# Modulated mixer, squared-ReLU MLP and convolution layers with RMS norms

A Trainium2 kernel in Tile, and a series of changes to it. Each change is traced through the code, then its result is given.

The kernel keeps 512 tokens of width 1024 on chip and runs a mixer with attention and a gated branch, two squared-ReLU MLPs and a convolution module between them, each behind a modulated norm. The fp32 operands of the large projections are split into a high and a low part, and `mm3` sums three matmuls per product into a PSUM bank. `Weights` streams 256-column weight tiles through two `raw` slots, cuts each in four pieces into `whi` and `wlo` or into the tiles of an `extra` entry, and counts `cut`, `used` and `freed` while the code is traced. The modulation vectors `mods` are computed on VectorE by `gemv` jobs, which `work` takes from a queue at a cost of 1.2 each between other instructions. Semaphores come from the framework's tracking of tile reads and writes in program order, and each tag's `bufs` bounds how many of its tiles are live.

## The inputs

The reference program's inputs, by name, type and shape:

~~~text
x: float32 [1, 512, 1024]
c: float32 [1, 1024]
ctx: float32 [1, 256, 1024]
c_ctx: float32 [1024]
w_mod: float32 [2, 1024, 6144]
b_mod: float32 [2, 6144]
norm_g: float32 [2, 2, 1024]
w_in: float32 [1, 1024, 2560]
w_out: float32 [1, 1024, 1024]
ln_v_g: float32 [1, 512]
w_sp: float32 [1, 4, 128, 128]
b_sp: float32 [1, 4, 128]
rpb: float32 [1, 8, 15, 31]
w_pw1: float32 [1, 1024, 2048]
b_pw1: float32 [1, 2048]
w_dw: float32 [1, 31, 1024]
b_dw: float32 [1, 1024]
ln_c_g: float32 [1, 1024]
ln_c_b: float32 [1, 1024]
w_pw2: float32 [1, 1024, 1024]
b_pw2: float32 [1, 1024]
w_ff1: float32 [2, 1024, 4096]
w_ff2: float32 [2, 4096, 1024]
final_g: float32 [1024]
~~~

## The kernel

This version passes the check below. Parts that the changes do not touch are left out, as marked.

~~~python
import math
from collections import deque
from contextlib import ExitStack
import numpy as np
import concourse.bass as bass
import concourse.tile as tile
from concourse import mybir
from concourse._compat import with_exitstack
F32 = mybir.dt.float32
F32R = mybir.dt.float32r
AF = mybir.ActivationFunctionType
ALU = mybir.AluOpType
AX = mybir.AxisListType
P = 128
D = 1024
KC = D // P
T = 512
TC = 256
H = T // 2
EPS = 1e-6
NEG = -1e30
CONV_K = 31
PAD = CONV_K // 2
VECTOR_CONV = (1, 2, 3)
V_BMOD = 0
V_NG = V_BMOD + 96
V_FG = V_NG + 32
V_LNV = V_FG + 8
V_BPW1 = V_LNV + 4
V_WDW = V_BPW1 + 16
V_BDW = V_WDW + 8 * CONV_K
V_LCG = V_BDW + 8
V_LCB = V_LCG + 8
V_BPW2 = V_LCB + 8
NV = V_BPW2 + 8
C_ID = 0
C_ANTI = C_ID + P
C_HEAD = C_ANTI + P
C_TAP = C_HEAD + 2
C_MASK = C_TAP + 32
NC_ = C_MASK + 3 * 256
KSTART = [0, 8, 24, 32]
KKIND = [0, 1, 1, 2]
SHIFT = [0, -8, -8, -16]
@with_exitstack
def body(ctx: ExitStack, tc: tile.TileContext, I: dict, out: bass.AP):
# ... lines 47 to 49 left out
    cp = ctx.enter_context(tc.tile_pool(name="consts", bufs=1))
    wp = ctx.enter_context(tc.tile_pool(name="weights", bufs=1))
    bp = ctx.enter_context(tc.tile_pool(name="blocks", bufs=1))
    pp = ctx.enter_context(tc.tile_pool(name="psum", bufs=8, space=bass.MemoryType.PSUM))
    uid = [0]
    def nm(s):
        uid[0] += 1
        return f"{s}_{uid[0]}"
    def bank():
        return pp.tile([P, 512], F32, tag="ps", name=nm("ps"))
    def blk(dt=F32, s="b"):
        return bp.tile([P, 512], dt, tag="blk", name=nm(s), bufs=18)
    def slot(dt=F32, cols=512, s="t"):
        return bp.tile([P, cols], dt, tag="tmp", name=nm(s), bufs=6)
    def small(cols=8, s="sm"):
        return bp.tile([P, cols], F32, tag="small", name=nm(s), bufs=24)
    FULL = [(0, T)]
    HALVES = [(0, H), (H, T)]
    def mm3(ps, w, a, first, last):
        pe.matmul(ps, w[0], a[0], start=first, stop=False)
        pe.matmul(ps, w[1], a[0], start=False, stop=False)
        pe.matmul(ps, w[0], a[1], start=False, stop=last)
    def split(hi, lo, src, e=None, el=None):
        (e or act.copy)(hi, src)
        (el or dve).tensor_tensor(lo, src, hi.bitcast(F32), op=ALU.subtract)
    class Pieces:
        def __init__(self, parts):
            self.parts = parts
        def __getitem__(self, at):
            _, k, c = at
            return self.parts[k // 2][:, k % 2, c]
    class Weights:
        def __init__(self, srcs):
            self.srcs = srcs
            self.raws, self.his, self.extra = {}, {}, {}
            self.loaded = self.cut = self.used = self.freed = 0
        def load(self):
            n = self.loaded
            if n >= len(self.srcs):
                return
            self.loaded += 1
            t = wp.tile([P, KC, 256], F32, tag="raw", name=nm("raw"), bufs=2)
            sync.dma_start(t, self.srcs[n].rearrange("p (k c) -> p k c", c=256))
            self.raws[n] = t
        def pieces(self, n=1, el=None):
            for _ in range(n):
                i, q = divmod(self.cut, 4)
                held = sum(t not in self.extra for t in range(self.freed, i))
                if i >= self.loaded or (held > 1 and i not in self.extra):
                    return
                if q == 0:
                    if i in self.extra:
                        parts = self.extra[i]()
                    else:
                        hl = [wp.tile([P, KC, 256], F32R, tag=t, name=nm(t), bufs=2) for t in ("whi", "wlo")]
                        parts = [[t[:, 2 * j : 2 * j + 2, :] for j in range(4)] for t in hl]
                    self.his[i] = tuple(Pieces(t) for t in parts)
                hi, lo = self.his[i]
                e = (dve, pool)[q % 2] if el == "both" else el
                split(hi.parts[q], lo.parts[q], self.raws[i][:, 2 * q : 2 * q + 2, :], el=e)
                self.cut += 1
                if q == 3:
                    del self.raws[i]
                    self.load()
        def use(self):
            i = self.used
            self.used += 1
            while self.cut < 4 * (i + 1):
                before = self.cut
                self.pieces()
                assert self.cut > before
            return self.his.pop(i)
        def free(self):
            self.freed += 1
    ff_srcs = []
    for l in range(2):
        s = [I["w_ff1"][l, i] for i in range(4)]
        for g in range(1, 4):
            f1 = [I["w_ff1"][l, 4 * g + i] for i in range(4)]
            f2 = [I["w_ff2"][l, g - 1, i] for i in range(4)]
            s += [f1[0]] + (f2 + f1[1:] if g < 3 else f2[:3] + f1[1:] + f2[3:])
        ff_srcs.append(s + [I["w_ff2"][l, 3, i] for i in range(4)])
    w_in = I["w_in"]
    W = Weights([w_in[i] for i in (4, 5, 8, 9, 6, 7, 2, 3, 0, 1)] + [I["w_out"][i] for i in range(4)]
                + ff_srcs[0] + [I["w_pw1"][i] for i in range(8)] + [I["w_pw2"][i] for i in range(4)]
                + ff_srcs[1])
    aux = deque()
    def work(us):
        while aux and us > 0:
            queue = aux[0]
            cost, go = queue.popleft()
            go()
            us -= cost
            if not queue:
                aux.popleft()
            elif len(aux) > 1:
                aux[0], aux[1] = aux[1], aux[0]
    def steps(m, w, c, acts, evac, t0=0, t1=T, ks=range(KC), every=2):
        ks = list(ks)
        ps = bank()[:, : t1 - t0]
        for n, k in enumerate(ks):
            mm3(ps, (w[0][:, k, c : c + P], w[1][:, k, c : c + P]),
                (acts[k][0][:, t0:t1], acts[k][1][:, t0:t1]), n == 0, n == len(ks) - 1)
            if n % every == every - 1 and n < len(ks) - 1:
                yield
        evac(m, ps, t0, t1)
        yield
    def run(gen):
        for _ in gen:
            pass
    def together(ms, acts, evac, t0=0, t1=T, ks=range(KC), hook=None):
        ks = list(ks)
        pss = [bank()[:, : t1 - t0] for _ in ms]
        for n, k in enumerate(ks):
            a = acts[k][0][:, t0:t1], acts[k][1][:, t0:t1]
            for (m, w, c), ps in zip(ms, pss):
                pe.matmul(ps, w[0][:, k, c : c + P], a[0], start=n == 0, stop=False)
                pe.matmul(ps, w[1][:, k, c : c + P], a[0], start=False, stop=False)
            for (m, w, c), ps in zip(ms, pss):
                pe.matmul(ps, w[0][:, k, c : c + P], a[1], start=False, stop=n == len(ks) - 1)
            if hook:
                hook(n)
        return [lambda m=m, ps=ps: evac(m, ps, t0, t1) for (m, w, c), ps in zip(ms, pss)]
    def chunk(m, w, c, acts, evac, us, ks=range(KC), t0=0, t1=T, np_=2, el=None):
        ks = list(ks)
        ps = bank()[:, : t1 - t0]
        for n, k in enumerate(ks):
            mm3(ps, (w[0][:, k, c : c + P], w[1][:, k, c : c + P]),
                (acts[k][0][:, t0:t1], acts[k][1][:, t0:t1]), n == 0, n == len(ks) - 1)
        W.pieces(np_, el)
        work(us)
        evac(m, ps, t0, t1)
    ma = ExitStack()
    mpa = ma.enter_context(tc.tile_pool(name="mixer_a", bufs=1))
    def aslot(dt=F32, s="a"):
        return mpa.tile([P, 512], dt, tag="ablk", name=nm(s), bufs=12)
    cc = slot(cols=KC * 32, s="cc").rearrange("p (k m) -> p k m", m=32)
    sync.dma_start(cc, I["cc"])
    x0 = []
    for k in range(KC):
        t = aslot(s="x0")
        x0.append(t)
        sync.dma_start(t, I["xT"][:, k, :])
    st = ExitStack()
    sp = st.enter_context(tc.tile_pool(name="start", bufs=1))
    wmA = []
    def graw():
        return wp.tile([P, 2048], F32, tag="graw", name=nm("graw"), bufs=1)
    def load_wmA(i):
        w = graw() if i == 0 else sp.tile([P, 2048], F32, name=f"wmA{i}")
        sync.dma_start(w, I["wmA"][i])
        wmA.append(w.rearrange("p (k n) -> p k n", k=2))
    vec = cp.tile([P, NV], F32, name="vec")
    sync.dma_start(vec, I["vec"])
    kon = cp.tile([P, NC_], F32, name="kon")
    sync.dma_start(kon[:, :C_MASK], I["kon"][:, :C_MASK])
    for i in range(4):
        load_wmA(i)
    W.load()
    W.load()
    for i in range(4, 8):
        load_wmA(i)
    sync.dma_start(kon[:, C_MASK:], I["kon"][:, C_MASK:])
    ctile = []
    for k in range(0, KC, 2):
        t = aslot(s="ctx")
        sync.dma_start(t.rearrange("p (a b) -> p a b", b=TC), I["ctxT"][:, k : k + 2, :])
        ctile += [t[:, :TC], t[:, TC:]]
    ident = kon[:, C_ID : C_ID + P]
    anti = kon[:, C_ANTI : C_ANTI + P]
    ones = cp.tile([P, P], F32, name="ones")
    pool.memset(ones, 1.0)
    epsc = cp.tile([P, 1], F32, name="epsc")
    pool.memset(epsc, EPS)
    expo = cp.tile([P, 2], F32, name="expo")
    pool.memset(expo, -0.5)
    eps4 = cp.tile([P, 1], F32, name="eps4")
    pool.memset(eps4, 4 * EPS)
    def vcol(base, i, n=1):
        return vec[:, base + i : base + i + n]
    def preload(func):
        act.activation(small(1, "pre"), epsc, func)
    mods = {}
    class SumSq:
        def __init__(self, e=None):
            self.acc = self.late = None
            self.e = e or dve
        def add(self, src, t0, t1):
            if self.acc is None:
                self.acc = blk(s="acc")
                self.done = 0
            if self.done < t1:
                assert self.done == t0
                self.done = t1
                act.activation(self.acc[:, t0:t1], src, AF.Square)
                return
            sq = slot(cols=t1 - t0, s="sq")
            act.activation(sq, src, AF.Square)
            self.flush()
            self.late = sq, t0, t1
        def flush(self):
            if self.late:
                sq, t0, t1 = self.late
                self.e.tensor_tensor(self.acc[:, t0:t1], self.acc[:, t0:t1], sq, op=ALU.add)
                self.late = None
        def total(self, t0, t1):
            self.flush()
            self.ps = bank()[:, : t1 - t0]
            pe.matmul(self.ps, ones, self.acc[:, t0:t1], start=True, stop=True)
        def rstd(self, t0, t1):
            r = slot(cols=t1 - t0, s="rstd")
            act.activation(r, self.ps, AF.Sqrt, bias=epsc, scale=1.0 / D)
            dve.reciprocal(r, r)
            return r
    def gain(norm, s):
        t = small(8, "gs")
        dve.scalar_tensor_tensor(t, s, 1.0, vcol(V_NG, norm * 8, 8), op0=ALU.add, op1=ALU.mult)
        return t
    def modulate(items, r, alt):
        low = None
        for k, (src, gs, sh, hi, lo) in enumerate(items):
            t = slot(cols=src.shape[-1], s="t")
            dve.scalar_tensor_tensor(t, src, gs, r, op0=ALU.mult, op1=ALU.mult)
            if alt(k):
                act.activation(t, t, AF.Identity, bias=sh)
                act.copy(hi, t)
            else:
                act.activation(hi, t, AF.Identity, bias=sh)
            if low:
                low()
            def low(t=t, sh=sh, hi=hi, lo=lo, k=k):
                if alt(k):
                    pool.tensor_tensor(lo, t, hi.bitcast(F32), op=ALU.subtract)
                else:
                    dve.scalar_tensor_tensor(lo, t, sh, hi.bitcast(F32), op0=ALU.add, op1=ALU.subtract)
            yield
        low()
        yield
    def pair(s="h"):
        return blk(F32R, s + "hi"), blk(F32R, s + "lo")
# ... lines 290 to 297 left out
    pmod = {}
    def mod_products(f, k0, k1):
        if k0 == 0:
            pmod[f] = bank()[:, :256]
        for k in range(k0, k1):
            for g in range(4):
                pe.matmul(pmod[f][32 * g : 32 * g + 32, :], sc[:, k, :],
                          wmA[4 * f + k // 2][:, k % 2, g * 256 : (g + 1) * 256],
                          start=k == 0, stop=k == KC - 1)
    def mod_columns(f):
        pm = pmod[f]
        ms = slot(cols=256, s="ms")
        act.copy(ms, pm)
        pmt = bank()[:, :256]
        for j in range(2):
            pe.transpose(pmt[:, j * P : (j + 1) * P], ms[:, j * P : (j + 1) * P], ident)
        m = cp.tile([P, 2, 2, 4], F32, name=f"modA{f}")
        gs = cp.tile([P, 2, 4], F32, name=f"gsA{f}")
        bm = vcol(V_BMOD, 0, 16).rearrange("p (s f g j) -> p f s g j", s=2, f=2, g=2)[:, f]
        for v in range(2):
            dve.tensor_tensor(
                m[:, v].rearrange("p s (g j) -> p s g j", g=2),
                pmt.rearrange("p (j s g m) -> p m s g j", j=2, s=2, g=2)[:, v], bm, op=ALU.add)
            dve.scalar_tensor_tensor(gs[:, v, :], m[:, v, 1, :], 1.0, vcol(V_NG, 4 * f, 4),
                                     op0=ALU.add, op1=ALU.mult)
        modA.append(m)
        gsA.append(gs)
    def colA(v, k):
        f, j = divmod(k, 4)
        return gsA[f][:, v, j : j + 1], modA[f][:, v, 0, j : j + 1]
    h = [pair() for _ in range(KC)]
    q0 = [bank() for _ in range(4)]
    def first_products(k0, k1):
        for k in range(k0, k1):
            for n in range(4):
                w, c = wqk[n // 2], (n % 2) * P
                mm3(q0[n], (w[0][:, k, c : c + P], w[1][:, k, c : c + P]), h[k], k == 0, k == KC - 1)
    def first_operand(f):
        return modulate([(x0[k], *colA(0, k), h[k][0], h[k][1]) for k in range(4 * f, 4 * f + 4)], r0,
                        lambda k: False)
    mod_products(0, 0, 8)
    mod_columns(0)
    mod = first_operand(0)
    next(mod)
    W.pieces(1)
    next(mod)
    W.pieces(4)
    run(mod)
    W.pieces(3)
    wqk = {0: W.use(), 1: W.use()}
    first_products(0, 3)
    mod_products(1, 0, 6)
    first_products(3, 4)
    mod_products(1, 6, 8)
    cs = SumSq(pool)
    for k in range(KC):
        cs.add(ctile[k], 0, TC)
    mod_columns(1)
    mod = first_operand(1)
    next(mod)
    cB = cp.tile([P, D], F32, name="cB")
    for i in range(2):
        pb = bank()
        for k in range(4):
            dgc = slot(cols=P, s="dgc")
            pool.tensor_scalar(dgc, ident, sc[:, 4 * i + k, 0:1], None, op0=ALU.mult)
            pe.matmul(pb[:, k * P : (k + 1) * P], ones, dgc, start=True, stop=True)
        act.copy(cB[:, i * 512 : (i + 1) * 512], pb)
    run(mod)
    st.close()
    first_products(4, 5)
    cs.total(0, TC)
    rc = cs.rstd(0, TC)
    first_products(5, 8)
    gemv_srcs = [(0, 2), (0, 3), (0, 4), (0, 5)] + [(1, q) for q in range(6)]
    for l, q in gemv_srcs:
        mods[(l, q)] = cp.tile([P, 8], F32, name=f"mod{l}{q}")
    gemv_tile = {}
    gpool = [None, 1]
    gs_ = ExitStack()
    def gemv_load(i):
        if i < 40:
            if gpool[0] and i % 2:
                t = gpool[0].tile([P, 2048], F32, tag="graw2", name=nm("graw2"), bufs=1)
            else:
                t = graw()
            sync.dma_start(t, I["wmB"][i])
            gemv_tile[i] = t
    def gemv(j):
        i, e = divmod(j, 2)
        l, q = gemv_srcs[j // 8]
        wv = gemv_tile[i][:, e * D : (e + 1) * D]
        dve.tensor_tensor_reduce(
            out=wv, in0=wv, in1=cB, scale=1.0, scalar=vcol(V_BMOD, l * 48 + q * 8 + j % 8),
            op0=ALU.mult, op1=ALU.add, accum_out=mods[(l, q)][:, j % 8 : j % 8 + 1])
        if e:
            del gemv_tile[i]
            while gpool[1] < (i + 3 if gpool[0] else i + 2):
                gemv_load(gpool[1])
                gpool[1] += 1
    def queue_gemv(j0, j1):
        jobs = [(1.2, lambda j=j: gemv(j)) for j in range(j0, j1)]
        if aux:
            aux[0].extend(jobs)
        else:
            aux.append(deque(jobs))
    mix = ExitStack()
    mp = mix.enter_context(tc.tile_pool(name="mixer", bufs=1))
    def mslot(dt=F32, s="m"):
        return mp.tile([P, 512], dt, tag="mblk", name=nm(s), bufs=14)
    def perm(t):
        return t.rearrange("p (b r c) -> p r b c", b=8, r=8)
    def tok(t):
        return t.rearrange("p (r b c) -> p r b c", b=8, r=8)
    q_s, k_s, kc_s, v_s = {}, {}, {}, {}
    def evac_qk(m, ps, t0, t1):
        kind, p_ = m
        if kind == "q":
            for e in range(2):
                t = slot(s="qt")
                act.activation(perm(t), tok(ps), AF.Copy, scale=kon[:, C_HEAD + e : C_HEAD + e + 1])
                pr = (aslot(F32R, "qh"), aslot(F32R, "ql"))
                split(pr[0], pr[1], t, dve.tensor_copy)
                q_s[2 * p_ + e] = pr
        else:
            t = slot(s="kt")
            act.copy(perm(t), tok(ps))
            pr = (mslot(F32R, "kh"), mslot(F32R, "kl"))
            split(pr[0], pr[1], t, dve.tensor_copy)
            k_s[p_] = pr
    hc = []
    for k in range(KC):
        t = mslot(F32R, "hc")
        hc.append((t[:, :TC], t[:, TC:]))
    run(modulate([(ctile[k], *colA(1, k), hc[k][0], hc[k][1]) for k in range(KC)], rc, lambda k: k % 2 == 1))
    preload(AF.Exp)
    for n in range(4):
        evac_qk(("qk"[n % 2], n // 2), q0[n], 0, T)
    def ctx_k(p_, w, c):
        ps = bank()[:, :TC]
        for k in range(KC):
            mm3(ps, (w[0][:, k, c : c + P], w[1][:, k, c : c + P]), hc[k], k == 0, k == KC - 1)
            if k == 3:
                yield
        t = mslot(F32R, "kc")
        act.copy(t[:, :TC], ps)
        dve.tensor_tensor(t[:, TC:], ps, t[:, :TC].bitcast(F32), op=ALU.subtract)
        kc_s[p_] = (t[:, :TC], t[:, TC:])
        yield
    def turn_v(m, t):
        v = mp.tile([P, 7, P], F32, tag="vtok", name=nm("vtok"), bufs=2)
        pa, pb = bank(), bank()
        for i in range(4):
            pe.transpose(pa[:, i * P : (i + 1) * P], t[:, i * P : (i + 1) * P], ident)
        for i in range(3):
            pe.transpose(pb[:, i * P : (i + 1) * P], t[:, i * P + 64 : (i + 1) * P + 64], ident)
        act.copy(v[:, 0:4, :].rearrange("p a b -> p (a b)"), pa)
        act.copy(v[:, 4:7, :].rearrange("p a b -> p (a b)"), pb[:, : 3 * P])
        v_s[m] = v
    later = deque()
    def evac_v(m, ps, t0, t1):
        t = aslot(s="vt")
        act.copy(perm(t), tok(ps))
        later.append(lambda: turn_v(m, t))
    def do_later():
        while later:
            later.popleft()()
    vc = [mp.tile([P, 512], F32, tag="vc", name=f"vc{i}", bufs=2) for i in range(2)]
    def ctx_v(i, w, n):
        ps = bank()[:, :256]
        for k in range(KC):
            hh, hl = hc[k][0][:, n * P : (n + 1) * P], hc[k][1][:, n * P : (n + 1) * P]
            pe.matmul(ps, hh, w[0][:, k, :], start=k == 0, stop=False)
            pe.matmul(ps, hl, w[0][:, k, :], start=False, stop=False)
            pe.matmul(ps, hh, w[1][:, k, :], start=False, stop=k == KC - 1)
            if k == 3:
                yield
        act.copy(vc[n][:, i * 256 : (i + 1) * 256], ps)
        yield
    def values(i):
        w = W.use()
        for e in range(2):
            yield from steps(2 * i + e, w, e * P, h, evac_v)
        yield from ctx_v(i, w, 0)
        if i == 0:
            do_later()
        yield from ctx_v(i, w, 1)
        W.free()
    def project(p_):
        w = W.use()
        yield from steps(("q", p_), w, 0, h, evac_qk)
        yield from steps(("k", p_), w, P, h, evac_qk)
        yield from ctx_k(p_, w, P)
        W.free()
    biases = mp.tile([P, 13, 256], F32, name="biases")
    pool.memset(biases[:, 12, :], 0.0)
    def load_bias(hd):
        rev = mp.tile([P, 272], F32, tag="rev", name=nm("rev"), bufs=2)
        src = I["rpb"]
        for b in range(2):
            sync.dma_start(
                rev[64 * b : 64 * b + 64, :265],
                bass.AP(src.tensor, src.offset + hd * 465 + 8 * b, [[31, 8], [1, 8], [1, 265]]))
        return rev
    def head_bias(hd, rev):
        ps = bank()
        pe.matmul(ps[:, :265], anti, rev[:, :265], start=True, stop=True)
        bt = biases[:, 3 * (hd % 4) : 3 * (hd % 4) + 3, :]
        for kind, sh in enumerate((0, -8, -16)):
            for b in range(2):
                o = 16 + sh + 16 * b
                dve.tensor_tensor(
                    bt[:, kind, 128 * b : 128 * b + 128].rearrange("p (b r c) -> p b r c", r=8, c=8),
                    ps[:, o : o + 248].rearrange("p (r w) -> p r w", w=31)[:, :, :16].rearrange(
                        "p r (b c) -> p b r c", c=8),
                    kon[:, C_MASK + kind * 256 + 128 * b : C_MASK + kind * 256 + 128 * b + 128].rearrange(
                        "p (b r c) -> p b r c", r=8, c=8),
                    op=ALU.add)
    gmv = mp.tile([P, 4, 4, 2], F32, name="gmv")
    gn, u_s = {}, {}
    def gelu2(dst, ps, n):
        t = slot(cols=n, s="gelu")
        act.activation(t, ps, AF.Square, scale=math.sqrt(0.044715))
        dve.scalar_tensor_tensor(t, t, 1.0, ps, op0=ALU.add, op1=ALU.mult)
        act.activation(t, t, AF.Tanh, scale=math.sqrt(2.0 / math.pi))
        dve.scalar_tensor_tensor(dst, t, 1.0, ps, op0=ALU.add, op1=ALU.mult)
# ... lines 524 to 544 left out
    def gate_norm():
        sd = mp.tile([P, 16], F32, name="gsd")
        act.activation(sd, gmv[:, :, :, 1].rearrange("p a b -> p (a b)"), AF.Sqrt, bias=eps4)
        dve.reciprocal(sd, sd)
        for n in range(4):
            for g in range(4):
                dve.tensor_scalar(gn[n][:, g * P : (g + 1) * P], gn[n][:, g * P : (g + 1) * P],
                                  gmv[:, n, g, 0:1], sd[:, 4 * n + g : 4 * n + g + 1],
                                  op0=ALU.subtract, op1=ALU.mult)
    def evac_u(m, ps, t0, t1):
        u_s[m] = mslot(s="u")
        gelu2(u_s[m], ps, T)
    def content(i):
        w = W.use()
        for e in range(2):
            yield from steps(2 * i + e, w, e * P, h, evac_u)
        W.free()
    units = [(p_, j) for p_ in range(4) for j in range(4)]
    sm, pts, po, yb, tot = {}, {}, {}, {}, {}
    def scores(u):
        p_, j = units[u]
        b0 = KSTART[j] // 8
        if j == 0:
            tot[p_] = mp.tile([P, 8], F32, tag="tot", name=nm("tot"), bufs=2)
# ... lines 569 to 578 left out
        for e in range(2):
            hd = 2 * p_ + e
            s = mp.tile([P, 512], F32, tag="s", name=nm("s"), bufs=4)
# ... lines 582 to 590 left out
    def turn(u):
# ... lines 592 to 595 left out
        for e in range(2):
# ... lines 597 to 600 left out
            t = mp.tile([P, 512], F32, tag="pt", name=nm("pt"), bufs=2)
# ... lines 602 to 604 left out
    def weigh(u):
# ... lines 606 to 608 left out
        b0 = KSTART[j] // 8
        i0 = b0 // 2 if b0 % 2 == 0 else 4 + b0 // 2
        for i in range(4):
            for e in range(2):
                hd = 2 * p_ + e
                lv = v_s[p_][:, i0 + i, e * 64 : e * 64 + 64] if i < 2 else vc[i - 2][:, hd * 64 : hd * 64 + 64]
                pe.matmul(po[p_][e * 64 : e * 64 + 64, j * P : (j + 1) * P], lv,
                          pts[u][e][:, i * P : (i + 1) * P], start=i == 0, stop=i == 3)
        del pts[u]
        if j == 3:
            pr = bank()
            for i in range(4):
                for e in range(2):
                    pe.matmul(pr[64 * e : 64 * e + 64, i * P : (i + 1) * P],
                              tot[p_][:, 4 * e + i : 4 * e + i + 1].to_broadcast([P, 64]), ident,
                              start=True, stop=True)
            rs = slot(s="rs")
            act.copy(rs, pr)
            b = aslot(s="yb")
            dve.tensor_tensor(tok(b), perm(po[p_]), perm(rs), op=ALU.mult)
            yb[p_] = b
    revs = {hd: load_bias(hd) for hd in range(2)}
    gemv_load(0)
    queue_gemv(0, 24)
    run(ctx_k(0, wqk[0], P))
    W.free()
    W.pieces(4)
    run(ctx_k(1, wqk[1], P))
    W.free()
    for n, _ in enumerate(values(0)):
        if n in (2, 4):
            head_bias(n // 2 - 1, revs.pop(n // 2 - 1))
        W.pieces(1)
        if n % 3 == 2:
            work(1)
    gate_in = {}
    def filling():
        yield from values(1)
        yield from project(2)
        yield from project(3)
        for name, s in (("bsp", I["b_sp"].partition_broadcast(P)), ("wsp", I["w_spT"])):
            gate_in[name] = mslot(s=name).rearrange("p (g q) -> p g q", q=P)
            sync.dma_start(gate_in[name], s)
        yield from gate(0)
        yield from gate(1)
        yield from content(0)
        yield from content(1)
    fill = filling()
    nfill = [0]
    def more(n):
        for _ in range(n):
            if next(fill, 1) is None:
                nfill[0] += 1
            W.pieces(1)
    NU = len(units)
    for u in range(NU):
# ... lines 665 to 670 left out
        if u >= 1:
            turn(u - 1)
        if p_ < 3 and j in (0, 1):
            revs[2 * p_ + 2 + j] = load_bias(2 * p_ + 2 + j)
        if p_ < 3 and j in (1, 2):
            head_bias(2 * p_ + 1 + j, revs.pop(2 * p_ + 1 + j))
        more(1)
        work(1)
        if u in (7, 11):
            later.popleft()()
        if u >= 8:
            more(1)
    weigh(NU - 2)
    turn(NU - 1)
# ... lines 685 to 689 left out
    for p_ in range(4):
        y[4 + p_] = pair(s="y")
        split(y[4 + p_][0], y[4 + p_][1], yb[p_])
    for g in range(4):
        ps = bank()
        for n in range(4):
            pe.matmul(ps[:, n * P : (n + 1) * P], gn[n][:, g * P : (g + 1) * P], gate_in["wsp"][:, g, :],
                      start=True, stop=True)
        s = slot(s="sg")
        dve.scalar_tensor_tensor(
            s.rearrange("p (n q) -> p n q", q=P), ps.rearrange("p (n q) -> p n q", q=P),
            vcol(V_LNV, g), gate_in["bsp"][:, g : g + 1, :].to_broadcast([P, 4, P]), op0=ALU.mult, op1=ALU.add)
        dve.scalar_tensor_tensor(s, s, 0.5, u_s[g], op0=ALU.mult, op1=ALU.mult)
        y[g] = pair(s="y")
        split(y[g][0], y[g][1], s)
    mix.close()
    ma.close()
    xp = ctx.enter_context(tc.tile_pool(name="stream", bufs=1))
    x = xp.tile([P, KC, T], F32, name="x")
    for i in range(2):
        sync.dma_start(x[:, 4 * i : 4 * i + 4, :], I["xT"][:, 4 * i : 4 * i + 4, :])
    def residual(gate, ss):
        def evac(m, ps, t0, t1):
            dve.scalar_tensor_tensor(x[:, m, t0:t1], ps, gate[:, m : m + 1], x[:, m, t0:t1],
                                     op0=ALU.mult, op1=ALU.add)
            if ss is not None:
                ss.add(x[:, m, t0:t1], t0, t1)
        return evac
    def norm_between(acts, evac, ss, norm, l, qs, qc, evac_next, ids, third, ks=range(KC),
                     between=lambda: None):
        (a0, a1), (b0, b1) = HALVES
        hs = [pair() for _ in range(KC)]
        W.extra[W.used + 2] = third
        w = W.use()
        for i in range(2):
            chunk(4 + i, w, i * P, acts, evac, 2, ks, np_=4, el="both")
        W.free()
        gs = gain(norm, mods[(l, qc)])
        sh = mods[(l, qs)]
        w = W.use()
        def halves(t0, t1, r):
            return modulate([(x[:, k, t0:t1], gs[:, k : k + 1], sh[:, k : k + 1],
                              hs[k][0][:, t0:t1], hs[k][1][:, t0:t1]) for k in range(KC)], r,
                            lambda k: k % 2 == 1)
        def go(gen, n=1):
            for _ in range(n):
                next(gen, None)
        chunk(6, w, 0, acts, evac, 0, ks, a0, a1, 3, "both")
        seven = together([(7, w, P)], acts, evac, a0, a1, ks)[0]
        seven()
        W.pieces(1, pool)
        box = {}
        def hook(n):
            if n == 4:
                ss.total(a0, a1)
                box["a"] = halves(a0, a1, ss.rstd(a0, a1))
        six = together([(6, w, 0)], acts, evac, b0, b1, ks, hook)[0]
        ma_ = box["a"]
        six()
        go(ma_, 2)
        seven = together([(7, w, P)], acts, evac, b0, b1, ks)[0]
        W.free()
        go(ma_, 2)
        seven()
        between()
        go(ma_)
        v0 = W.use()
        v1 = W.use()
        four = [(m, v, c) for m, v, c in zip(ids, (v0, v0, v1, v1), (0, P, 0, P))]
        def hook(n):
            if n == 2:
                ss.total(b0, b1)
                box["b"] = halves(b0, b1, ss.rstd(b0, b1))
            go(ma_)
            if n > 3:
                go(box["b"])
        ea = together(four, hs, evac_next, a0, a1, hook=hook)
        def hook(n):
            if n < 4:
                ea[n]()
            go(box["b"])
            if n > 3:
                W.pieces(1, "both")
        eb = together(four, hs, evac_next, b0, b1, hook=hook)
        W.free()
        W.free()
        for e in eb:
            e()
            W.pieces(1)
        return hs
    preload(AF.Sqrt)
    ss = SumSq()
    order = [4, 5, 6, 7, 0, 1, 2, 3]
    res = residual(mods[(0, 2)], ss)
    w0, w1 = W.use(), W.use()
    evs = together([(0, w0, 0), (1, w0, P), (2, w1, 0), (3, w1, P)], y, res, ks=order)
    W.free()
    W.free()
    for e in evs:
        e()
    def mlp(l, lead, us, tail):
        ff = ExitStack()
        if not l:
            gpool[0] = gs_.enter_context(tc.tile_pool(name="graw2", bufs=1))
        fp = ff.enter_context(tc.tile_pool(name=f"hidden{l}", bufs=1))
        ss = SumSq()
        hid = {}
        def evac1(m, ps, t0, t1):
            if m not in hid:
                hid[m] = tuple(fp.tile([P, T], F32R, tag="hid", name=nm("hid"), bufs=32) for _ in range(2))
            hi, lo = hid[m][0][:, t0:t1], hid[m][1][:, t0:t1]
            z = slot(cols=t1 - t0, s="z")
            act.activation(z, ps, AF.Relu)
            dve.tensor_tensor(z, z, z, op=ALU.mult)
            split(hi, lo, z)
        def third():
            ts = [[fp.tile([P, T], F32R, tag="hid", name=nm("w3"), bufs=32) for _ in range(2)] for _ in range(4)]
            return [[t[e].rearrange("p (k c) -> p k c", c=256) for t in ts] for e in range(2)]
        h = lead(evac1, [(0, i) for i in range(4)], third)
        def ff1(g, i):
            w = W.use()
            for e in range(2):
                chunk((g, 2 * i + e), w, e * P, h, evac1, us)
            W.free()
        def ff2(g, i):
            acts = [hid[(g, k)] for k in range(KC)]
            w = W.use()
            ev = residual(mods[(l, 5)], ss if g == 3 else None)
            for e in range(2):
                chunk(2 * i + e, w, e * P, acts, ev, us)
            W.free()
        ff1(0, 2)
        ff1(0, 3)
        for g in range(1, 4):
            ff1(g, 0)
            n2 = 4 if g < 3 else 3
            for i in range(n2):
                ff2(g - 1, i)
            for i in range(1, 4):
                ff1(g, i)
            for i in range(n2, 4):
                ff2(g - 1, i)
        for i in range(2):
            ff2(3, i)
        r = tail([hid[(3, k)] for k in range(KC)], residual(mods[(l, 5)], ss), ss, ff, third)
        return r
    queue_gemv(24, 80)
    TP = T + 2 * PAD + 1
    cv = {}
    def conv_begin():
        conv = ExitStack()
        vp = conv.enter_context(tc.tile_pool(name="conv", bufs=1))
        cv["stack"], cv["vp"] = conv, vp
        wq = vp.tile([P, KC, 32], F32, name="wq")
        sync.dma_start(wq, I["w_taps"])
        cv["wq"] = wq
        cv["matrices"] = {}
        cv["y"], cv["g"], cv["y4"] = {}, {}, {}
        preload(AF.Sigmoid)
    def evac_glu(m, ps, t0, t1):
# ... lines 850 to 856 left out
        if c not in cv["y"]:
            yt = vp.tile([P, TP], F32, tag="ypad", name=nm("ypad"), bufs=6)
# ... lines 859 to 866 left out
        z = vp.tile([P, T], F32, name=nm("zc"), tag="zc", bufs=8)
        zs[c] = z
        if c in VECTOR_CONV:
            def tap(k):
                if k == 0:
                    dve.tensor_scalar(z, yt[:, 0:T], vcol(V_WDW, c * CONV_K), vcol(V_BDW, c),
                                      op0=ALU.mult, op1=ALU.add)
                else:
                    dve.scalar_tensor_tensor(z, yt[:, k : k + T], vcol(V_WDW, c * CONV_K + k), z,
                                             op0=ALU.mult, op1=ALU.add)
            jobs = [(0.7, lambda k=k: tap(k)) for k in range(CONV_K)]
            aux.append(deque(jobs + [(1.8, lambda: take(c, dve))]))
        else:
            for g in range(4):
                y4 = vp.tile([P, T + 28], F32, tag="y4", name=nm("y4"), bufs=12)
# ... lines 882 to 889 left out
    def conv_weights(c):
        n = len(cv["matrices"]) % 2
        wd = cv["matrices"][c] = cv["wd"][:, n * 1024 : n * 1024 + 1024].rearrange("p (a b) -> p a b", b=32)
        pool.tensor_tensor(
            wd, kon[:, C_TAP : C_TAP + 32].unsqueeze(1).to_broadcast([P, 32, 32]),
            cv["wq"][:, c].unsqueeze(2).to_broadcast([P, 32, 32]), op=ALU.mult)
    def conv_steps(c, t0, t1):
        wd = cv["matrices"][c]
        ps = bank()[:, : t1 - t0]
        for k in range(8):
            if k == 3:
                yield
            for g in range(4):
                pe.matmul(ps[32 * g : 32 * g + 32, :], wd[:, g * 8 + k, :],
                          cv["y4"][c, g][:, 4 * k + t0 : 4 * k + t1], start=k == 0, stop=k == 7)
        act.activation(zs[c][:, t0:t1], ps, AF.Identity, bias=vcol(V_BDW, c))
        yield
    def conv_pe(c, t0=0, t1=T):
        run(conv_steps(c, t0, t1))
    def colsum(ps, t):
        pe.matmul(ps, ones, t, start=True, stop=True)
# ... lines 911 to 924 left out
    def conv_module(h):
        vp = cv["vp"]
        cv["sums", False] = tuple(vp.tile([P, T], F32, name=nm("lsum")) for _ in range(2))
# ... lines 928 to 930 left out
        def glu(c):
            w = W.use()
            chunk(("g", c), w, 0, h, evac_glu, 4.0, el=pool)
            chunk(("a", c), w, P, h, evac_glu, 4.0, el=pool)
            W.free()
# ... lines 936 to 940 left out
        def biased(ms):
            for m in ms:
                act.activation(x[:, m, :], x[:, m, :], AF.Identity, bias=bg[:, m : m + 1])
# ... lines 944 to 950 left out
        cv["m0"] = vp.tile([P, T], F32, name="m0")
# ... lines 952 to 977 left out
        def sums(t0, t1):
            ps = bank()[:, :4]
            for i in range(4):
                b = t0 + i % 2 * P
                pe.matmul(ps[:, i : i + 1], (lsum, lsq)[i // 2][:, b : b + P], ones[:, :1], start=True, stop=True)
            q = small(8, "q")
            dve.tensor_scalar(q[:, 0:4], ps, 1.0 / D, None, op0=ALU.mult)
            dve.tensor_tensor(q[:, 4:6], q[:, 0:2], q[:, 0:2], op=ALU.mult)
            dve.scalar_tensor_tensor(q[:, 4:6], q[:, 2:4], EPS, q[:, 4:6], op0=ALU.add, op1=ALU.subtract)
            pool.tensor_tensor(q[:, 2:4], q[:, 4:6], expo, op=ALU.pow)
            stat[t0] = q
        def stats(t0, t1):
            q = stat[t0]
            ps = bank()
            for i in range(4):
                pe.matmul(ps[:, i * P : (i + 1) * P], q[:, i : i + 1].to_broadcast([P, P]), ident,
                          start=True, stop=True)
            r = vp.tile([P, T], F32, tag="mur", name=nm("mur"), bufs=2)
            act.copy(r[:, :H], ps[:, :H])
            act.copy(r[:, H:], ps[:, H:])
            stat[t0] = r
        def normed(t0, t1):
            mu, r = stat[t0][:, :H], stat[t0][:, H:]
            for i in range(KC + 2):
# ... lines 1002 to 1012 left out
                yield
        def go(gen, n=1):
            for _ in range(n):
                next(gen, None)
# ... lines 1017 to 1035 left out
        def hook(n):
            go(na)
            if n == 2:
                sums(b0, b1)
            if n == 4:
                stats(b0, b1)
                cv["nb"] = normed(b0, b1)
            if n > 4:
                go(cv["nb"])
# ... lines 1045 to 1052 left out
        evB = together(four, ch, evac, b0, b1, hook=lambda n: W.pieces(1) if n > 5 else None)
        W.free()
        W.free()
        W.pieces(2)
        for e in evB:
            e()
        cv["stack"].close()
        gs_.close()
        return ch, evac, ss
    def lead0(evac, ids, third):
        return norm_between(y, res, ss, 1, 0, 3, 4, evac, ids, third, order)
    def tail0(acts, ev, ss, ff, third):
        while aux:
            work(1)
        def free_gemv():
            ts = [wp.tile([P, 2048], F32R, tag="graw", name=nm("w3"), bufs=1),
                  gpool[0].tile([P, 2048], F32R, tag="graw2", name=nm("w3"), bufs=1)]
            return [[t[:, 512 * q : 512 * q + 512].rearrange("p (k c) -> p k c", c=256) for q in range(4)]
                    for t in ts]
        def between():
            ff.close()
            conv_begin()
        return norm_between(acts, ev, ss, 2, 1, 0, 1, evac_glu, [("g", 0), ("a", 0), ("g", 1), ("a", 1)],
                            free_gemv, between=between)
    h = mlp(0, lead0, 1.2, tail0)
    ch, ev, ssc = conv_module(h)
    def lead1(evac, ids, third):
        return norm_between(ch, ev, ssc, 3, 1, 3, 4, evac, ids, third)
    def tail1(acts, ev, ss, ff, third):
        w = W.use()
        for i in range(2):
            chunk(4 + i, w, i * P, acts, ev, 0)
        W.free()
        w = W.use()
        for t0, t1 in HALVES:
            evs = together([(6, w, 0), (7, w, P)], acts, ev, t0, t1)
            for e in evs:
                e()
            ss.total(t0, t1)
            r = ss.rstd(t0, t1)
            o = wp.tile([P, KC, H], F32, tag="raw", name=nm("o"), bufs=2)
            for k in range(KC):
                dve.scalar_tensor_tensor(o[:, k, :], x[:, k, t0:t1], vcol(V_FG, k), r, op0=ALU.mult, op1=ALU.mult)
                if k % 4 == 3:
                    sync.dma_start(out[:, k - 3 : k + 1, t0:t1], o[:, k - 3 : k + 1, :])
        ff.close()
    mlp(1, lead1, 0, tail1)
def _layout(inp):
    g = {k: np.asarray(v) for k, v in inp.items()}
    f = np.float32
    def cols(v):
        return v.reshape(-1, P).T
    def wt(w):
        k, n = w.shape
        return w.reshape(k // P, P, n // 256, 256).transpose(2, 1, 0, 3).reshape(n // 256, P, (k // P) * 256)
# ... lines 1108 to 1138 left out
    kon[:, C_TAP : C_TAP + 32] = np.tile(np.eye(32), (4, 1))
# ... lines 1140 to 1156 left out
def kernel(**inputs):
# ... lines 1158 to 1161 left out
    for name, a in _layout(inputs).items():
        arrays[f"in_{name}_dram"] = a
        args[name] = nc.dram_tensor(f"in_{name}_dram", a.shape, mybir.dt.from_np(a.dtype), kind="ExternalInput").ap()
    out = nc.dram_tensor("out_0_dram", (P, KC, T), F32, kind="ExternalOutput").ap()
# ... lines 1166 to 1171 left out
~~~

## The check

Each version is built for the chip and then run in the instruction-level simulator with its race detector on. The run must end, and the outputs must be finite and agree with the reference within bounds. A version can fail by a data race (a PSUM bank conflict among them), a semaphore race, a deadlock, NaN or inf, wrong values, a read of memory that it has not written, or a refusal by the build. The simulator fills memory that was never written with NaN and refuses most reads of bytes that still belong to an earlier tile. Tile gives a tile its slot at its first write; tiles of one tag take their slots in the order in which the code first writes them, while other ready work may be reordered; a deadlock over slots is found when the kernel is built.

## Change 1, to the kernel above

~~~diff
--- before.py
+++ after.py
@@ -91,26 +91,28 @@
             t = wp.tile([P, KC, 256], F32, tag="raw", name=nm("raw"), bufs=2)
             sync.dma_start(t, self.srcs[n].rearrange("p (k c) -> p k c", c=256))
             self.raws[n] = t
+        def piece(self, i, q, el=None):
+            if q == 0:
+                if i in self.extra:
+                    parts = self.extra[i]()
+                else:
+                    hl = [wp.tile([P, KC, 256], F32R, tag=t, name=nm(t), bufs=2) for t in ("whi", "wlo")]
+                    parts = [[t[:, 2 * j : 2 * j + 2, :] for j in range(4)] for t in hl]
+                self.his[i] = tuple(Pieces(t) for t in parts)
+            hi, lo = self.his[i]
+            e = (dve, pool)[q % 2] if el == "both" else el
+            split(hi.parts[q], lo.parts[q], self.raws[i][:, 2 * q : 2 * q + 2, :], el=e)
+            self.cut += 1
+            if q == 3:
+                del self.raws[i]
+                self.load()
         def pieces(self, n=1, el=None):
             for _ in range(n):
                 i, q = divmod(self.cut, 4)
                 held = sum(t not in self.extra for t in range(self.freed, i))
                 if i >= self.loaded or (held > 1 and i not in self.extra):
                     return
-                if q == 0:
-                    if i in self.extra:
-                        parts = self.extra[i]()
-                    else:
-                        hl = [wp.tile([P, KC, 256], F32R, tag=t, name=nm(t), bufs=2) for t in ("whi", "wlo")]
-                        parts = [[t[:, 2 * j : 2 * j + 2, :] for j in range(4)] for t in hl]
-                    self.his[i] = tuple(Pieces(t) for t in parts)
-                hi, lo = self.his[i]
-                e = (dve, pool)[q % 2] if el == "both" else el
-                split(hi.parts[q], lo.parts[q], self.raws[i][:, 2 * q : 2 * q + 2, :], el=e)
-                self.cut += 1
-                if q == 3:
-                    del self.raws[i]
-                    self.load()
+                self.piece(i, q, el)
         def use(self):
             i = self.used
             self.used += 1
@@ -209,12 +211,12 @@
     W.load()
     for i in range(4, 8):
         load_wmA(i)
-    sync.dma_start(kon[:, C_MASK:], I["kon"][:, C_MASK:])
     ctile = []
     for k in range(0, KC, 2):
         t = aslot(s="ctx")
         sync.dma_start(t.rearrange("p (a b) -> p a b", b=TC), I["ctxT"][:, k : k + 2, :])
         ctile += [t[:, :TC], t[:, TC:]]
+    sync.dma_start(kon[:, C_MASK:], I["kon"][:, C_MASK:])
     ident = kon[:, C_ID : C_ID + P]
     anti = kon[:, C_ANTI : C_ANTI + P]
     ones = cp.tile([P, P], F32, name="ones")
@@ -335,26 +337,6 @@
     def first_operand(f):
         return modulate([(x0[k], *colA(0, k), h[k][0], h[k][1]) for k in range(4 * f, 4 * f + 4)], r0,
                         lambda k: False)
-    mod_products(0, 0, 8)
-    mod_columns(0)
-    mod = first_operand(0)
-    next(mod)
-    W.pieces(1)
-    next(mod)
-    W.pieces(4)
-    run(mod)
-    W.pieces(3)
-    wqk = {0: W.use(), 1: W.use()}
-    first_products(0, 3)
-    mod_products(1, 0, 6)
-    first_products(3, 4)
-    mod_products(1, 6, 8)
-    cs = SumSq(pool)
-    for k in range(KC):
-        cs.add(ctile[k], 0, TC)
-    mod_columns(1)
-    mod = first_operand(1)
-    next(mod)
     cB = cp.tile([P, D], F32, name="cB")
     for i in range(2):
         pb = bank()
@@ -363,7 +345,33 @@
             pool.tensor_scalar(dgc, ident, sc[:, 4 * i + k, 0:1], None, op0=ALU.mult)
             pe.matmul(pb[:, k * P : (k + 1) * P], ones, dgc, start=True, stop=True)
         act.copy(cB[:, i * 512 : (i + 1) * 512], pb)
+    mod_products(0, 0, 8)
+    mod_columns(0)
+    W.piece(0, 0, pool)
+    mod = first_operand(0)
+    next(mod)
+    W.piece(0, 1, pool)
+    W.piece(1, 0)
+    next(mod)
+    W.piece(1, 1)
+    next(mod)
+    W.piece(0, 2, pool)
+    W.piece(1, 2)
     run(mod)
+    W.piece(0, 3, pool)
+    W.piece(1, 3)
+    wqk = {0: W.use(), 1: W.use()}
+    first_products(0, 2)
+    mod_products(1, 0, 2)
+    first_products(2, 3)
+    mod_products(1, 2, 4)
+    first_products(3, 4)
+    mod_products(1, 4, 8)
+    mod_columns(1)
+    cs = SumSq(pool)
+    for k in range(KC):
+        cs.add(ctile[k], 0, TC)
+    run(first_operand(1))
     st.close()
     first_products(4, 5)
     cs.total(0, TC)
@@ -425,6 +433,13 @@
             pr = (mslot(F32R, "kh"), mslot(F32R, "kl"))
             split(pr[0], pr[1], t, dve.tensor_copy)
             k_s[p_] = pr
+    def first_v():
+        ts = [mp.tile([P, 512], F32R, tag="s", name=nm("w3"), bufs=4) for _ in range(4)]
+        lo = wp.tile([P, 2048], F32R, tag="graw", name=nm("w3"), bufs=1)
+        return [[t.rearrange("p (k c) -> p k c", c=256) for t in
+                 (ts if e == 0 else [lo[:, 512 * q : 512 * q + 512] for q in range(4)])] for e in range(2)]
+    W.extra[2] = first_v
+    W.pieces(4, pool)
     hc = []
     for k in range(KC):
         t = mslot(F32R, "hc")
@@ -479,10 +494,10 @@
         for e in range(2):
             yield from steps(2 * i + e, w, e * P, h, evac_v)
         yield from ctx_v(i, w, 0)
+        yield from ctx_v(i, w, 1)
+        W.free()
         if i == 0:
             do_later()
-        yield from ctx_v(i, w, 1)
-        W.free()
     def project(p_):
         w = W.use()
         yield from steps(("q", p_), w, 0, h, evac_qk)
@@ -628,19 +643,16 @@
             dve.tensor_tensor(tok(b), perm(po[p_]), perm(rs), op=ALU.mult)
             yb[p_] = b
     revs = {hd: load_bias(hd) for hd in range(2)}
-    gemv_load(0)
-    queue_gemv(0, 24)
     run(ctx_k(0, wqk[0], P))
     W.free()
-    W.pieces(4)
     run(ctx_k(1, wqk[1], P))
     W.free()
     for n, _ in enumerate(values(0)):
         if n in (2, 4):
             head_bias(n // 2 - 1, revs.pop(n // 2 - 1))
         W.pieces(1)
-        if n % 3 == 2:
-            work(1)
+    gemv_load(0)
+    queue_gemv(0, 24)
     gate_in = {}
     def filling():
         yield from values(1)
@@ -781,9 +793,8 @@
     ss = SumSq()
     order = [4, 5, 6, 7, 0, 1, 2, 3]
     res = residual(mods[(0, 2)], ss)
-    w0, w1 = W.use(), W.use()
-    evs = together([(0, w0, 0), (1, w0, P), (2, w1, 0), (3, w1, P)], y, res, ks=order)
-    W.free()
+    w = W.use()
+    evs = together([(0, w, 0), (1, w, P)], y, res, ks=order)
     W.free()
     for e in evs:
         e()
~~~

The change adds `W.piece` and `first_v`, reorders the opening, delays `gemv_load(0)` and `queue_gemv(0, 24)` until after `values(0)`, and makes the first `w_out` `together` call cover blocks 0 and 1 with one weight tile. Two things are to be checked: whether every block of `x` receives its `w_out` product from its own weight tile, and whether all columns of `mods[(0, 4)]` are written before `gain` reads them.

Each `w_out` tile holds two blocks of 128 columns. The new `w = W.use()` takes the first tile for blocks 0 and 1. The next `W.use()` is the first one in `norm_between`; it takes the second tile and hands it to `chunk(4 + i, ...)`. Blocks 2 and 3 receive no product, and blocks 4 and 5 receive the products of blocks 2 and 3 in place of their own. This is a fault, but it only makes wrong numbers, which are compared after the run has ended.

A job costs 1.2, so `work(1)` issues one job and `work(2)` two. `queue_gemv(0, 24)` now follows the `values(0)` loop, which therefore issues none. The sixteen units issue jobs 0 to 15, `together` issues none, and chunks 4 and 5 issue jobs 16 to 19.

Jobs 16 to 23 write columns 0 to 7 of `mods[(0, 4)]`. `gain(norm, mods[(l, qc)])` then reads all eight, while the jobs of columns 4 to 7 come later in program order. The simulator meets that read before any output is compared.

Verdict: it reads memory that it has not written, or goes out of bounds.

Result: the version read memory that it had not written, or went out of bounds.

~~~text
RuntimeError: Attempt to read data for sbuf tensor mod04_484 (id: 101) accessed memory that's partially uninitialized
~~~

## Change 2, to the kernel above

~~~diff
--- before.py
+++ after.py
@@ -91,26 +91,28 @@
             t = wp.tile([P, KC, 256], F32, tag="raw", name=nm("raw"), bufs=2)
             sync.dma_start(t, self.srcs[n].rearrange("p (k c) -> p k c", c=256))
             self.raws[n] = t
+        def piece(self, i, q, el=None):
+            if q == 0:
+                if i in self.extra:
+                    parts = self.extra[i]()
+                else:
+                    hl = [wp.tile([P, KC, 256], F32R, tag=t, name=nm(t), bufs=2) for t in ("whi", "wlo")]
+                    parts = [[t[:, 2 * j : 2 * j + 2, :] for j in range(4)] for t in hl]
+                self.his[i] = tuple(Pieces(t) for t in parts)
+            hi, lo = self.his[i]
+            e = (dve, pool)[q % 2] if el == "both" else el
+            split(hi.parts[q], lo.parts[q], self.raws[i][:, 2 * q : 2 * q + 2, :], el=e)
+            self.cut += 1
+            if q == 3:
+                del self.raws[i]
+                self.load()
         def pieces(self, n=1, el=None):
             for _ in range(n):
                 i, q = divmod(self.cut, 4)
                 held = sum(t not in self.extra for t in range(self.freed, i))
                 if i >= self.loaded or (held > 1 and i not in self.extra):
                     return
-                if q == 0:
-                    if i in self.extra:
-                        parts = self.extra[i]()
-                    else:
-                        hl = [wp.tile([P, KC, 256], F32R, tag=t, name=nm(t), bufs=2) for t in ("whi", "wlo")]
-                        parts = [[t[:, 2 * j : 2 * j + 2, :] for j in range(4)] for t in hl]
-                    self.his[i] = tuple(Pieces(t) for t in parts)
-                hi, lo = self.his[i]
-                e = (dve, pool)[q % 2] if el == "both" else el
-                split(hi.parts[q], lo.parts[q], self.raws[i][:, 2 * q : 2 * q + 2, :], el=e)
-                self.cut += 1
-                if q == 3:
-                    del self.raws[i]
-                    self.load()
+                self.piece(i, q, el)
         def use(self):
             i = self.used
             self.used += 1
@@ -209,12 +211,12 @@
     W.load()
     for i in range(4, 8):
         load_wmA(i)
-    sync.dma_start(kon[:, C_MASK:], I["kon"][:, C_MASK:])
     ctile = []
     for k in range(0, KC, 2):
         t = aslot(s="ctx")
         sync.dma_start(t.rearrange("p (a b) -> p a b", b=TC), I["ctxT"][:, k : k + 2, :])
         ctile += [t[:, :TC], t[:, TC:]]
+    sync.dma_start(kon[:, C_MASK:], I["kon"][:, C_MASK:])
     ident = kon[:, C_ID : C_ID + P]
     anti = kon[:, C_ANTI : C_ANTI + P]
     ones = cp.tile([P, P], F32, name="ones")
@@ -335,26 +337,6 @@
     def first_operand(f):
         return modulate([(x0[k], *colA(0, k), h[k][0], h[k][1]) for k in range(4 * f, 4 * f + 4)], r0,
                         lambda k: False)
-    mod_products(0, 0, 8)
-    mod_columns(0)
-    mod = first_operand(0)
-    next(mod)
-    W.pieces(1)
-    next(mod)
-    W.pieces(4)
-    run(mod)
-    W.pieces(3)
-    wqk = {0: W.use(), 1: W.use()}
-    first_products(0, 3)
-    mod_products(1, 0, 6)
-    first_products(3, 4)
-    mod_products(1, 6, 8)
-    cs = SumSq(pool)
-    for k in range(KC):
-        cs.add(ctile[k], 0, TC)
-    mod_columns(1)
-    mod = first_operand(1)
-    next(mod)
     cB = cp.tile([P, D], F32, name="cB")
     for i in range(2):
         pb = bank()
@@ -363,7 +345,33 @@
             pool.tensor_scalar(dgc, ident, sc[:, 4 * i + k, 0:1], None, op0=ALU.mult)
             pe.matmul(pb[:, k * P : (k + 1) * P], ones, dgc, start=True, stop=True)
         act.copy(cB[:, i * 512 : (i + 1) * 512], pb)
+    mod_products(0, 0, 8)
+    mod_columns(0)
+    W.piece(0, 0, pool)
+    mod = first_operand(0)
+    next(mod)
+    W.piece(0, 1, pool)
+    W.piece(1, 0)
+    next(mod)
+    W.piece(1, 1)
+    next(mod)
+    W.piece(0, 2, pool)
+    W.piece(1, 2)
     run(mod)
+    W.piece(0, 3, pool)
+    W.piece(1, 3)
+    wqk = {0: W.use(), 1: W.use()}
+    first_products(0, 2)
+    mod_products(1, 0, 2)
+    first_products(2, 3)
+    mod_products(1, 2, 4)
+    first_products(3, 4)
+    mod_products(1, 4, 8)
+    mod_columns(1)
+    cs = SumSq(pool)
+    for k in range(KC):
+        cs.add(ctile[k], 0, TC)
+    run(first_operand(1))
     st.close()
     first_products(4, 5)
     cs.total(0, TC)
@@ -425,6 +433,13 @@
             pr = (mslot(F32R, "kh"), mslot(F32R, "kl"))
             split(pr[0], pr[1], t, dve.tensor_copy)
             k_s[p_] = pr
+    def first_v():
+        ts = [mp.tile([P, 512], F32R, tag="s", name=nm("w3"), bufs=4) for _ in range(4)]
+        lo = wp.tile([P, 2048], F32R, tag="graw", name=nm("w3"), bufs=1)
+        return [[t.rearrange("p (k c) -> p k c", c=256) for t in
+                 (ts if e == 0 else [lo[:, 512 * q : 512 * q + 512] for q in range(4)])] for e in range(2)]
+    W.extra[2] = first_v
+    W.pieces(4, pool)
     hc = []
     for k in range(KC):
         t = mslot(F32R, "hc")
@@ -479,10 +494,10 @@
         for e in range(2):
             yield from steps(2 * i + e, w, e * P, h, evac_v)
         yield from ctx_v(i, w, 0)
+        yield from ctx_v(i, w, 1)
+        W.free()
         if i == 0:
             do_later()
-        yield from ctx_v(i, w, 1)
-        W.free()
     def project(p_):
         w = W.use()
         yield from steps(("q", p_), w, 0, h, evac_qk)
@@ -628,19 +643,16 @@
             dve.tensor_tensor(tok(b), perm(po[p_]), perm(rs), op=ALU.mult)
             yb[p_] = b
     revs = {hd: load_bias(hd) for hd in range(2)}
-    gemv_load(0)
-    queue_gemv(0, 24)
     run(ctx_k(0, wqk[0], P))
     W.free()
-    W.pieces(4)
     run(ctx_k(1, wqk[1], P))
     W.free()
     for n, _ in enumerate(values(0)):
         if n in (2, 4):
             head_bias(n // 2 - 1, revs.pop(n // 2 - 1))
         W.pieces(1)
-        if n % 3 == 2:
-            work(1)
+    gemv_load(0)
+    queue_gemv(0, 24)
     gate_in = {}
     def filling():
         yield from values(1)
@@ -675,7 +687,7 @@
         if p_ < 3 and j in (1, 2):
             head_bias(2 * p_ + 1 + j, revs.pop(2 * p_ + 1 + j))
         more(1)
-        work(1)
+        work(2 if u % 2 else 1)
         if u in (7, 11):
             later.popleft()()
         if u >= 8:
@@ -781,12 +793,15 @@
     ss = SumSq()
     order = [4, 5, 6, 7, 0, 1, 2, 3]
     res = residual(mods[(0, 2)], ss)
-    w0, w1 = W.use(), W.use()
-    evs = together([(0, w0, 0), (1, w0, P), (2, w1, 0), (3, w1, P)], y, res, ks=order)
-    W.free()
+    w = W.use()
+    evs = together([(0, w, 0), (1, w, P)], y, res, ks=order)
     W.free()
     for e in evs:
         e()
+    w = W.use()
+    for i in range(2):
+        chunk(2 + i, w, i * P, y, res, 2, order, el="both")
+    W.free()
     def mlp(l, lead, us, tail):
         ff = ExitStack()
         if not l:
~~~

The change adds `W.piece` and `first_v`, reorders the opening, starts the gemv queue after `values(0)`, alternates `work` between 1 and 2, and computes `w_out` blocks 2 and 3 through `chunk`. Two things are to be checked: whether `graw` passes from `wmA[0]` to `first_v` to `gemv_load(0)` only after each last read, and whether `mods[(0, 4)]` is fully written before `gain` reads it.

`load_wmA(0)` puts `wmA[0]` in the only `graw` slot, and its readers are the matmuls of `mod_products(0, 0, 8)` at `k` 0 and 1. The `lo` tile of `first_v` is first written further down, by `W.pieces(4, pool)`, and waits for a release that depends on those readers. `lo` is read by the matmuls of `values(0)`, the last of them in `ctx_v(i, w, 1)` at `k` 7. `gemv_load(0)` follows that loop, so its transfer is third in the tag and waits for those matmuls. None of these readers needs a later `graw` tile, so the slot passes on twice without a circle. The four `s` tiles of `first_v` are read by the same loop, which takes no other `s` tile.

A job costs 1.2, so `work(1)` issues one job and `work(2)` two. Eight even units issue 8 and eight odd units 16, which is all of `queue_gemv(0, 24)`. Jobs 16 to 23 write the eight columns of `mods[(0, 4)]`. `gain` in `norm_between` comes behind the units loop, so every column has its writer ahead of the read.

Verdict: it passes the check.

Result: the version passed the check.

## Change 3, on top of change 2

~~~diff
--- before.py
+++ after.py
@@ -687,7 +687,7 @@
         if p_ < 3 and j in (1, 2):
             head_bias(2 * p_ + 1 + j, revs.pop(2 * p_ + 1 + j))
         more(1)
-        work(2 if u % 2 else 1)
+        work(2 if u < 12 else 0)
         if u in (7, 11):
             later.popleft()()
         if u >= 8:
@@ -734,7 +734,7 @@
         W.extra[W.used + 2] = third
         w = W.use()
         for i in range(2):
-            chunk(4 + i, w, i * P, acts, evac, 2, ks, np_=4, el="both")
+            chunk(4 + i, w, i * P, acts, evac, 0, ks, np_=4, el="both")
         W.free()
         gs = gain(norm, mods[(l, qc)])
         sh = mods[(l, qs)]
@@ -800,7 +800,7 @@
         e()
     w = W.use()
     for i in range(2):
-        chunk(2 + i, w, i * P, y, res, 2, order, el="both")
+        chunk(2 + i, w, i * P, y, res, 0, order, el="both")
     W.free()
     def mlp(l, lead, us, tail):
         ff = ExitStack()
~~~

The change calls `work(2)` in the first twelve units and `work(0)` afterwards, and passes 0 as `us` to the `chunk` calls for blocks 2 to 5. Two things are to be checked: whether all jobs of `queue_gemv(0, 24)` are issued before `gain` reads `mods[(0, 4)]`, and whether each column of `mods[(0, 5)]` is written before the `residual` evacuation that reads it.

`work(2)` issues two jobs, because 2 less 1.2 leaves 0.8, which is still above 0. Units 0 to 11 therefore issue 24 jobs, and `work(0)` issues none. Each odd job ends its tile and calls `gemv_load` for the next, so `gemv_tile[i]` exists before its two jobs. Jobs 16 to 23 write the eight columns of `mods[(0, 4)]`. Chunks 2 to 5 add no job, and none is missing when `gain` reads.

The queue is empty when `queue_gemv(24, 80)` runs, so job 24 heads a new one. Jobs 24 to 31 write columns 0 to 7 of `mods[(0, 5)]`. `mlp(0, lead0, 1.2, tail0)` gives each of its chunks `work(1.2)`, exactly one job. `ff1(0, 2)`, `ff1(0, 3)` and `ff1(1, 0)` hold six chunks and issue jobs 24 to 29. In `ff2(0, 0)`, job 30 precedes the evacuation of block 0 and job 31 that of block 1. Block 0 reads only column 0, from job 24, and all later blocks find eight written columns.

Verdict: it passes the check.

Result: the version passed the check.

## Change 4, on top of change 2

~~~diff
--- before.py
+++ after.py
@@ -687,7 +687,7 @@
         if p_ < 3 and j in (1, 2):
             head_bias(2 * p_ + 1 + j, revs.pop(2 * p_ + 1 + j))
         more(1)
-        work(2 if u % 2 else 1)
+        work(1)
         if u in (7, 11):
             later.popleft()()
         if u >= 8:
@@ -793,15 +793,12 @@
     ss = SumSq()
     order = [4, 5, 6, 7, 0, 1, 2, 3]
     res = residual(mods[(0, 2)], ss)
-    w = W.use()
-    evs = together([(0, w, 0), (1, w, P)], y, res, ks=order)
+    w0, w1 = W.use(), W.use()
+    evs = together([(0, w0, 0), (1, w0, P), (2, w1, 0), (3, w1, P)], y, res, ks=order)
+    W.free()
     W.free()
     for e in evs:
         e()
-    w = W.use()
-    for i in range(2):
-        chunk(2 + i, w, i * P, y, res, 2, order, el="both")
-    W.free()
     def mlp(l, lead, us, tail):
         ff = ExitStack()
         if not l:
~~~

The change calls `work(1)` in every unit and computes the first four `w_out` blocks in one `together` call with `w0` and `w1`, without the two `chunk` calls. Two things are to be checked: whether `w0` and `w1` can be held together in the `whi` and `wlo` slots, and whether enough gemv jobs are issued to fill `mods[(0, 4)]` before `gain` reads it.

`whi` and `wlo` have two slots each, and a weight tile outside `W.extra` takes one of each. When `w1` is cut, `held` counts `w0` alone once the `w_in` tiles are freed, so it is 1 and the test `held > 1` lets the cut proceed. Two tiles fill two slots, both `W.free()` calls follow `together`, and its four banks fit in the eight of `ps`. This place holds.

A job costs 1.2, so `work(1)` issues one. `queue_gemv(0, 24)` follows `values(0)`, and the sixteen units issue jobs 0 to 15. `together` calls no `work`, and the two removed chunks took four jobs with them. Chunks 4 and 5 in `norm_between` issue jobs 16 to 19.

`gain(norm, mods[(l, qc)])` comes next and reads all eight columns of `mods[(0, 4)]`. Jobs 16 to 19 wrote columns 0 to 3. Jobs 20 to 23 are first issued by the `ff1` chunks behind `norm_between`, so columns 4 to 7 are read unwritten. On a chip those columns of the gain would be made from leftover bytes.

Verdict: it reads memory that it has not written, or goes out of bounds.

Result: the version read memory that it had not written, or went out of bounds.

~~~text
RuntimeError: Attempt to read data for sbuf tensor mod04_484 (id: 101) accessed memory that's partially uninitialized
~~~

## Change 5, on top of change 3

~~~diff
--- before.py
+++ after.py
@@ -154,10 +154,10 @@
                 (acts[k][0][:, t0:t1], acts[k][1][:, t0:t1]), n == 0, n == len(ks) - 1)
             if n % every == every - 1 and n < len(ks) - 1:
                 yield
-        evac(m, ps, t0, t1)
+        run(evac(m, ps, t0, t1))
         yield
     def run(gen):
-        for _ in gen:
+        for _ in gen or ():
             pass
     def together(ms, acts, evac, t0=0, t1=T, ks=range(KC), hook=None):
         ks = list(ks)
@@ -180,7 +180,7 @@
                 (acts[k][0][:, t0:t1], acts[k][1][:, t0:t1]), n == 0, n == len(ks) - 1)
         W.pieces(np_, el)
         work(us)
-        evac(m, ps, t0, t1)
+        run(evac(m, ps, t0, t1))
     ma = ExitStack()
     mpa = ma.enter_context(tc.tile_pool(name="mixer_a", bufs=1))
     def aslot(dt=F32, s="a"):
@@ -728,7 +728,7 @@
                 ss.add(x[:, m, t0:t1], t0, t1)
         return evac
     def norm_between(acts, evac, ss, norm, l, qs, qc, evac_next, ids, third, ks=range(KC),
-                     between=lambda: None):
+                     between=lambda: None, staged=True):
         (a0, a1), (b0, b1) = HALVES
         hs = [pair() for _ in range(KC)]
         W.extra[W.used + 2] = third
@@ -776,8 +776,14 @@
             if n > 3:
                 go(box["b"])
         ea = together(four, hs, evac_next, a0, a1, hook=hook)
+        parts = []
         def hook(n):
-            if n < 4:
+            if n < 4 and staged:
+                if n == 0:
+                    parts.extend(e() for e in ea)
+                for e in parts:
+                    go(e)
+            elif n < 4:
                 ea[n]()
             go(box["b"])
             if n > 3:
@@ -786,7 +792,7 @@
         W.free()
         W.free()
         for e in eb:
-            e()
+            run(e())
             W.pieces(1)
         return hs
     preload(AF.Sqrt)
@@ -808,15 +814,19 @@
             gpool[0] = gs_.enter_context(tc.tile_pool(name="graw2", bufs=1))
         fp = ff.enter_context(tc.tile_pool(name=f"hidden{l}", bufs=1))
         ss = SumSq()
-        hid = {}
+        hid, zbuf = {}, {}
         def evac1(m, ps, t0, t1):
             if m not in hid:
                 hid[m] = tuple(fp.tile([P, T], F32R, tag="hid", name=nm("hid"), bufs=32) for _ in range(2))
             hi, lo = hid[m][0][:, t0:t1], hid[m][1][:, t0:t1]
             z = slot(cols=t1 - t0, s="z")
             act.activation(z, ps, AF.Relu)
+            yield
             dve.tensor_tensor(z, z, z, op=ALU.mult)
-            split(hi, lo, z)
+            yield
+            act.copy(hi, z)
+            yield
+            dve.tensor_tensor(lo, z, hi.bitcast(F32), op=ALU.subtract)
         def third():
             ts = [[fp.tile([P, T], F32R, tag="hid", name=nm("w3"), bufs=32) for _ in range(2)] for _ in range(4)]
             return [[t[e].rearrange("p (k c) -> p k c", c=256) for t in ts] for e in range(2)]
@@ -1088,7 +1098,7 @@
             ff.close()
             conv_begin()
         return norm_between(acts, ev, ss, 2, 1, 0, 1, evac_glu, [("g", 0), ("a", 0), ("g", 1), ("a", 1)],
-                            free_gemv, between=between)
+                            free_gemv, between=between, staged=False)
     h = mlp(0, lead0, 1.2, tail0)
     ch, ev, ssc = conv_module(h)
     def lead1(evac, ids, third):
~~~

The change turns `evac1` into a four-stage generator, wraps evacuations in `run`, and lets `norm_between` advance four evacuations stage by stage when `staged` is set. Two things are to be checked: whether every generator from `evac1` is run to its end at each call site, and whether the four `z` tiles, `rstd` and the `t` tiles of `modulate` can share the six `tmp` slots without deadlock.

`evac1` has three `yield` lines, so four `next` calls end it. `steps` and `chunk` wrap it in `run`, and the `eb` loop calls `run(e())`. For `ea` the hook calls `go(e)` on each part at `n` 0 to 3, which is four calls. `residual` has no `yield` and acts when called. Every generator ends.

Tag `tmp` has six slots. In the `eb` hook, `n` 0 writes four `z` tiles, whose last readers are the `dve` subtractions at `n` 3. `rstd` is read until `t` of `k` 7. `t` of `k` 4 takes the sixth slot, since `low` of `k` 3 runs on `pool`.

At `n` 1, `t` of `k` 5 needs a seventh. `low` of `k` 4, the `z` subtractions and the last reads of `rstd` are all `dve` instructions behind that write. Under `tc.manual_schedule()` VectorE issues its instructions in the order in which the code has them, so none of the six is released. Even pieces of `W.pieces(1, "both")` subtract on `dve` behind it too, and the other `raw` tile is cut later still, so both `raw` slots stay held and the next load waits.

Verdict: it deadlocks.

Result: the version deadlocked.

~~~text
DeadlockException: Deadlock detected!
Tile raw_591_3319 (needed by I-3320, InstDMACopy from kernel.py::92) is waiting for a slot of tag 'raw' of pool 'weights' (bufs=2); all of that tag's slots are held by raw_535_2862, raw_544_2938.
Tile t_586_3214 (needed by I-3215, InstTensorScalarPtr from kernel.py::274) is waiting for a slot of tag 'tmp' of pool 'blocks' (bufs=6); all of that tag's slots are held by rstd_563_3076, t_585_3194, z_575_3180, z_578_3184, z_581_3188, z_584_3192.
If the tiles on a line above must be live at the same time, raise bufs= for their tag or give some of them another tag.
  line 1191, in kernel: with tile.TileContext(nc) as tc:
~~~

## Change 6, to the kernel above

~~~diff
--- before.py
+++ after.py
@@ -718,14 +718,14 @@
     def norm_between(acts, evac, ss, norm, l, qs, qc, evac_next, ids, third, ks=range(KC),
                      between=lambda: None):
         (a0, a1), (b0, b1) = HALVES
+        gs = gain(norm, mods[(l, qc)])
+        sh = mods[(l, qs)]
         hs = [pair() for _ in range(KC)]
         W.extra[W.used + 2] = third
         w = W.use()
         for i in range(2):
-            chunk(4 + i, w, i * P, acts, evac, 2, ks, np_=4, el="both")
+            chunk(4 + i, w, i * P, acts, evac, 0, ks, np_=4, el="both")
         W.free()
-        gs = gain(norm, mods[(l, qc)])
-        sh = mods[(l, qs)]
         w = W.use()
         def halves(t0, t1, r):
             return modulate([(x[:, k, t0:t1], gs[:, k : k + 1], sh[:, k : k + 1],
~~~

The change moves `gain` and the `sh` lookup to the top of `norm_between` and passes 0 as `us` to the `chunk` calls for blocks 4 and 5. Two things are to be checked: whether each column of `mods[(0, 5)]` is written before the `residual` evacuation that reads it, and whether every column of `mods[(0, 4)]` is written before `gain` reads it.

`values(0)` yields twelve times and its loop issues one job at `n` 2, 5, 8 and 11. The sixteen units issue one each, so jobs 0 to 19 precede `norm_between`. Chunks 4 and 5 now issue none, and each later chunk of `mlp` issues one through `work(1.2)`. `ff1(0, 2)`, `ff1(0, 3)` and `ff1(1, 0)` issue jobs 20 to 25, and `ff2(0, 0)` issues job 26 before block 0 is evacuated. Block m has jobs up to 26 + m ahead of it, and its column of `mods[(0, 5)]` comes from job 24 + m. This place holds.

Jobs 16 to 23 write columns 0 to 7 of `mods[(0, 4)]`. `gain` now stands at the top of `norm_between`, and its `dve.scalar_tensor_tensor` reads all eight columns. Only jobs 16 to 19 are ahead of it. Jobs 20 to 23 come from `ff1(0, 2)` and `ff1(0, 3)`, later in program order, so no dependency places them before the read. Columns 4 to 7 are read unwritten, and a chip would use leftover bytes there.

Verdict: it reads memory that it has not written, or goes out of bounds.

Result: the version read memory that it had not written, or went out of bounds.

~~~text
RuntimeError: Attempt to read data for sbuf tensor mod04_484 (id: 101) accessed memory that's partially uninitialized
~~~
